# A change to a kernel

A Trainium2 kernel in Tile. Each change is traced through the code before it is run; then its result is given, and at the end why.

## The inputs

From the reference program:

~~~python
D_MODEL = 1024
BATCH = 1
SEQ = 256
DEPTH = 2
CTX_LEN = 256
GRID_W = 64
EPS = 1e-6
A_HEADS = 4
A_QK = 128
A_V = 256
A_WIDTH = A_HEADS * A_V
A_CHUNK = 64
F_BIAS_LO = 3.0
F_BIAS_HI = 6.0
B_HEADS = 8
B_QK = 64
B_V = 128
B_WIDTH = B_HEADS * B_V
B_QBLOCK = 128
ROPE_AXIS_DIM = B_QK // 2
ROPE_THETA = 10000.0
C_GROUPS = 4
C_GROUP_DIM = 256
C_WIDTH = C_GROUPS * C_GROUP_DIM
N_BRANCH = 3
COL_SIZES = (
    A_HEADS * A_QK, A_HEADS * A_QK, A_WIDTH, 4 * A_HEADS, A_WIDTH, A_WIDTH,
    B_HEADS * 2 * B_QK, B_HEADS * 2 * B_QK, B_WIDTH, B_WIDTH,
    C_WIDTH, C_WIDTH,
    N_BRANCH * D_MODEL,
)
D_IN = 2 * A_HEADS * A_QK + 3 * A_WIDTH + 4 * A_HEADS + 4 * B_HEADS * B_QK + 2 * B_WIDTH + 2 * C_WIDTH + N_BRANCH * D_MODEL
kernel_name = "hybrid_mlstm_diffattn_fourier_prefix_block"
_drawn_inputs = setup_inputs
def setup_inputs(seed: int = 0) -> dict:
    key = jax.random.key(seed)
    ks = jax.random.split(key, 24)
    f32 = jnp.float32
    nrm = lambda k, shape, s: jax.random.normal(k, shape, f32) * s
    f_base = jnp.linspace(F_BIAS_LO, F_BIAS_HI, A_HEADS, dtype=f32)
    zeros_h = jnp.zeros((A_HEADS,), f32)
    b_if = jnp.concatenate([zeros_h, f_base, zeros_h, f_base])[None, :] + nrm(ks[8], (DEPTH, 4 * A_HEADS), 0.1)
    return {
        "x": nrm(ks[0], (BATCH, SEQ, D_MODEL), 1.0),
        "c": nrm(ks[1], (BATCH, D_MODEL), 1.0),
        "ctx": nrm(ks[2], (BATCH, CTX_LEN, D_MODEL), 1.0),
        "c_ctx": nrm(ks[3], (D_MODEL,), 1.0),
        "norm_w": 1.0 + nrm(ks[4], (DEPTH, D_MODEL), 0.02),
        "w_ada": nrm(ks[5], (DEPTH, D_MODEL, 3 * D_MODEL), 0.5 * D_MODEL ** -0.5),
        "b_ada": nrm(ks[6], (DEPTH, 3 * D_MODEL), 0.02),
        "w_in": nrm(ks[7], (DEPTH, D_MODEL, D_IN), D_MODEL ** -0.5),
        "b_if": b_if,
        "a_norm_w": 1.0 + nrm(ks[9], (DEPTH, A_WIDTH), 0.02),
        "q_norm_w": 1.0 + nrm(ks[10], (DEPTH, B_QK), 0.02),
        "k_norm_w": 1.0 + nrm(ks[11], (DEPTH, B_QK), 0.02),
        "lambda_q1": nrm(ks[12], (DEPTH, B_QK), 0.1),
        "lambda_k1": nrm(ks[13], (DEPTH, B_QK), 0.1),
        "lambda_q2": nrm(ks[14], (DEPTH, B_QK), 0.1),
        "lambda_k2": nrm(ks[15], (DEPTH, B_QK), 0.1),
        "subln_w": 1.0 + nrm(ks[16], (DEPTH, B_V), 0.02),
        "w_a_out": nrm(ks[17], (DEPTH, A_WIDTH, D_MODEL), A_WIDTH ** -0.5),
        "w_b_out": nrm(ks[18], (DEPTH, B_WIDTH, D_MODEL), B_WIDTH ** -0.5),
        "w_c_out": nrm(ks[19], (DEPTH, C_WIDTH, D_MODEL), C_WIDTH ** -0.5),
        "w_out": nrm(ks[20], (DEPTH, D_MODEL, D_MODEL), D_MODEL ** -0.5),
    }
def setup_inputs(seed=0):
    import zlib
    import numpy as np
    out = dict(_drawn_inputs(seed))
    spreads = {}
    factors = {'norm_w': 8.0,
     'b_ada': 2.995,
     'a_norm_w': 8.0,
     'q_norm_w': 8.0,
     'k_norm_w': 8.0,
     'lambda_q1': 8.0,
     'lambda_k1': 6.671,
     'lambda_q2': 6.597,
     'lambda_k2': 8.0,
     'subln_w': 8.0}
    for name, (base, spread) in spreads.items():
        noise = np.random.default_rng([zlib.crc32(name.encode()), seed]).standard_normal(out[name].shape)
        drawn = base * np.exp(spread * noise) if base else spread * noise
        out[name] = jnp.asarray(drawn.astype(out[name].dtype))
    for name, factor in factors.items():
        out[name] = (out[name] * factor).astype(out[name].dtype)
    return out
~~~

## The kernel

This version passes the check below. Parts that the changes do not touch are left out, as marked.

~~~python
import math
from contextlib import ExitStack
import numpy as np
import concourse.bass as bass
import concourse.tile as tile
from concourse import mybir
from concourse._compat import with_exitstack
F32 = mybir.dt.float32
F32R = mybir.dt.float32r
ACTF = mybir.ActivationFunctionType
ALU = mybir.AluOpType
AX = mybir.AxisListType
# ... lines 13 to 16 left out
DEPTH = 2
KT = 8
O_AQ, O_AK, O_AV, O_AG, O_AO, O_AZ = 0, 512, 1024, 2048, 2064, 3088
O_BQ, O_BK, O_BV, O_BZ = 4112, 5136, 6160, 7184
O_CU, O_CZ, O_MG = 8208, 9232, 10256
NGEN = 28
# ... lines 23 to 28 stand in the diff
    if stream == 0:
        return [(o[0], 0, 256, 0), (o[1], 128 * o[1], 128, 256)]
    return [(o[0], 256, 256, 0), (o[1], 256, 256, 256), (o[2], 256, 256, 512), (o[3], 128 * o[3], 128, 768)]
def shape_constants():
# ... lines 33 to 38 left out
    rows = 256 // 64
    row = np.repeat(np.arange(rows, dtype=np.float32), 64)
    col = np.tile(np.arange(64, dtype=np.float32), rows)
    inv = (np.float32(10000.0) ** (-np.arange(0, 32, 2, dtype=np.float32) / np.float32(32))).astype(np.float32)
    ar = (row[:, None] * inv).astype(np.float32)
    ac = (col[:, None] * inv).astype(np.float32)
    cr, sr, cc, sc = np.cos(ar), np.sin(ar), np.cos(ac), np.sin(ac)
# ... lines 46 to 59 left out
def hybrid_kernel(ctx: ExitStack, tc: tile.TileContext, t):
    nc = tc.nc
    x_in, ctx_in, out = t["x"], t["ctx"], t["out"]
    const = ctx.enter_context(tc.tile_pool(name="const", bufs=1))
    wp = ctx.enter_context(tc.tile_pool(name="wp", bufs=1))
    gp = ctx.enter_context(tc.tile_pool(name="gp", bufs=1))
    sp = ctx.enter_context(tc.tile_pool(name="sp", bufs=1))
    pp = ctx.enter_context(tc.tile_pool(name="pp", bufs=1, space=PSUM))
# ... lines 68 to 73 stand in the diff
    def ctile(shape, dt, tag):
        return const.tile(shape, dt, tag=tag, name=nm(tag))
    def gen(shape, dt, name):
        return gp.tile(shape, dt, tag="g", name=nm(name), bufs=NGEN)
    def small(shape, tag, bufs=2, dt=F32):
        return sp.tile(shape, dt, tag=tag, name=nm(tag), bufs=bufs)
    def ps_main():
        return pp.tile([128, 512], F32, tag="pm", name=nm("pm"), bufs=MAINB)
    def ps_side():
        return pp.tile([128, 512], F32, tag="ps", name=nm("ps"), bufs=SIDEB)
    def ps_two():
        return pp.tile([128, 2, 512], F32, tag="p2", name=nm("p2"), bufs=TWOB)
    def f32(ap):
        return ap.bitcast(F32)
    def mm(o, a, b, start, stop):
        nc.tensor.matmul(out=o, lhsT=a, rhs=b, start=start, stop=stop)
    def split(src, hi, lo, scale=None):
        if scale is None:
            nc.scalar.copy(hi, src)
            nc.vector.tensor_tensor(lo, src, f32(hi), op=ALU.subtract)
        else:
            nc.scalar.activation(out=hi, in_=src, func=ACTF.Copy, scale=scale)
            nc.vector.scalar_tensor_tensor(lo, src, scale, f32(hi), op0=ALU.mult, op1=ALU.subtract)
# ... lines 97 to 101 left out
    selb = misc[:, 514:770].rearrange("p (j b) -> p j b", j=2)
# ... lines 103 to 108 left out
    xt = {}
    def load_x(i):
        xt[i] = gen([128, 1024], F32, "xt")
        src = ctx_in if i < 2 else x_in
        r0 = 128 * (i % 2)
# ... lines 114 to 158 left out
        nc.gpsimd.tensor_tensor(ss, ss, chalf.to_broadcast(shape), op=ALU.pow)
    def layer_params(l):
        p = {}
        lamt = gen([128, 4, 64], F32, "lamt")
        for i, n in enumerate(("lambda_q1", "lambda_k1", "lambda_q2", "lambda_k2")):
            nc.gpsimd.dma_start(out=lamt[:, i, :], in_=t[n][l:l + 1, :].to_broadcast([128, 64]))
        pr = gen([128, 2, 64], F32, "lampr")
        nc.vector.tensor_tensor(pr, lamt[:, 0:4:2, :], lamt[:, 1:4:2, :], op=ALU.mult)
        ls = small([128, 2], "lams", 1)
        nc.vector.tensor_reduce(ls, pr, axis=AX.X, op=ALU.add)
        nc.scalar.activation(out=ls, in_=ls, func=ACTF.Exp)
        nlam = small([128, 1], "nlam", 2)
        nc.vector.scalar_tensor_tensor(nlam, ls[:, 1:2], lam_init[l], ls[:, 0:1], op0=ALU.subtract, op1=ALU.subtract)
        p["nlam"] = nlam
        for i, n in enumerate(("q_norm_w", "k_norm_w")):
            wb = small([128, 64], f"wb{i}", 1)
            nc.gpsimd.dma_start(out=wb, in_=t[n][l:l + 1, :].to_broadcast([128, 64]))
            cw = small([128, 2, 64], f"cw{i}", 1)
            nc.vector.tensor_tensor(cw, ropet[:, :, 0:64], wb.unsqueeze(1).to_broadcast([128, 2, 64]), op=ALU.mult)
            sw = small([128, 2, 64], f"sw{i}", 1)
            wv = wb.rearrange("p (a h f) -> p a h f", a=2, h=2)
            rv = ropet[:, :, 64:128].rearrange("p t (a h f) -> p t a h f", a=2, h=2)
            sv = sw.rearrange("p t (a h f) -> p t a h f", a=2, h=2)
            for tt in range(2):
                for hh in range(2):
                    nc.vector.tensor_tensor(sv[:, tt, :, hh, :], rv[:, tt, :, hh, :], wv[:, :, 1 - hh, :], op=ALU.mult)
            p["qk"[i]] = (wb, cw, sw)
        bcol = small([128, 1], "bcol", 2)
        nc.vector.memset(bcol, 0.0)
        for src, dst in ((0, 0), (1, 64), (2, 32), (3, 96)):
            nc.gpsimd.dma_start(out=bcol[dst:dst + 4, :],
# ... lines 190 to 207 stand in the diff
            mm(ps[32 * g:32 * g + 32, :], sct[:, k, :], raws[k // 2][:, k % 2, :], k < 4, k >= 4 and g > 0)
        mm(ps[0:32, :], bsel, brow, False, True)
        nc.scalar.copy(dst, ps)
    abt = {}
    def ada_cols(l, piece, rows, pc):
        for b in range(4):
            blk = 4 * piece + b
            mm(pc[:, 2 * blk:2 * blk + 2], rows[:, 128 * b:128 * (b + 1)], sel, True, True)
    def ada_finish(l, pc):
        ab = small([128, 2, 8, 2], "ab", 2)
        pv = pc[:, 0:32].rearrange("p (w k j) -> p w k j", w=2, j=2)
        nc.vector.tensor_copy(ab[:, 1], pv[:, 0])
        nc.vector.scalar_tensor_tensor(ab[:, 0], pv[:, 1], 1.0, nwcol[:, l, :].unsqueeze(2).to_broadcast([128, 8, 2]),
                                       op0=ALU.add, op1=ALU.mult)
        abt[l] = ab
# ... lines 223 to 232 stand in the diff
            nc.vector.tensor_copy(acc[:, 8 * p:8 * p + 8], pc[:, 8 * p:8 * p + 8])
        ada_finish(l, acc)
    grow = {}
    def ada_gate_gen(l):
# ... lines 237 to 253 stand in the diff
    def norm_stats(xtile):
        junk = gen([128, 1024], F32, "junk")
        ss = small([128, 1], "nss", 4)
        nc.scalar.activation(out=junk, in_=xtile, func=ACTF.Square, accum_out=ss)
        rstd_of(ss, D, [128, 1])
        nc.vector.tensor_scalar(junk, xtile, ss, None, op0=ALU.mult)
        return junk
    def norm_apply(l, i, src, base):
        ab = abt[l]
        st = 0 if i < 2 else 1
# ... lines 264 to 272 stand in the diff
        for k in range(4):
            nc.tensor.transpose(v[:, k, :], xs[:, 128 * (4 * b + k):128 * (4 * b + k + 1)], ident)
        return v
    plan = []
    made = {}
    emitted = {"raw": 0, "split": 0}
    def emit_raw(i):
        r = wp.tile([128, 4, 256], F32, tag="raw", name=nm("raw"), bufs=RAWB)
        p, srcs = plan[i]
# ... lines 282 to 286 left out
    def emit_split(i):
        r = made[i]
        h = wp.tile([128, 4, 256], F32R, tag="wh", name=nm("wh"), bufs=WB)
        lo = wp.tile([128, 4, 256], F32R, tag="wl", name=nm("wl"), bufs=WB)
        split(r, h, lo)
        made[i] = (h, lo)
    def prefetch(i):
        while emitted["split"] < min(i + WB, len(plan)):
            while emitted["raw"] < min(emitted["split"] + RAWB, len(plan)):
                emit_raw(emitted["raw"])
                emitted["raw"] += 1
            emit_split(emitted["split"])
            emitted["split"] += 1
    cursor = [0]
    def next_piece():
        i = cursor[0]
        cursor[0] += 1
        prefetch(i)
        return made.pop(i)
    def wcols(w, *cols):
        srcs = [(w[:, c:c + n], n) for c, n in cols]
        plan.append((0, srcs))
        plan.append((1, srcs))
    def three(o, a, b, first, last):
        (ah, al), (bh, bl) = a, b
        mm(o, ah, bh, first, False)
        mm(o, ah, bl, False, False)
        mm(o, al, bh, False, last)
    def hslice(kt, t0, n):
        return hTh[:, kt, t0:t0 + n], hTl[:, kt, t0:t0 + n]
    def fm_chunk(rhs, evac, ntok):
        if isinstance(ntok, int):
            ntok = (ntok, ntok)
        shared = sum(ntok) <= 512
        if shared:
            b = ps_main()
            outs = [b[:, 0:ntok[0]], b[:, ntok[0]:ntok[0] + ntok[1]]]
        else:
            outs = [None, None]
        for p in range(2):
            wh, wl = next_piece()
            for u in range(2):
                if outs[u] is None:
                    outs[u] = ps_main()[:, 0:ntok[u]]
                for k in range(4):
# ... lines 332 to 358 stand in the diff
        rec = {"g": g, "due": clock[0], "done": False}
        side.append(rec)
        return rec
# ... lines 362 to 373 left out
    def run(g):
        for ns in g:
            tick(ns)
    def drain(recs):
        for r in recs:
            while not r["done"]:
                step(r)
    def hrhs(t0, n):
        return lambda u, kt: hslice(kt, t0, n)
    def hlhs(kt, i):
        return hTh[:, kt, 128 * i:128 * i + 128], hTl[:, kt, 128 * i:128 * i + 128]
    def layer(l, P):
        last = l == DEPTH - 1
        T0 = 256 if last else 0
        NTOK = 512 - T0
        TILES = [2, 3] if last else [0, 1, 2, 3]
        NTL = len(TILES)
        w_in = t["w_in"][l]
        ST = {}
# ... lines 393 to 411 left out
        def gates_side():
# ... lines 413 to 430 left out
            def cum(p, rev, o, src, init):
                n = src.shape[-1]
                if rev:
                    o, src = o[:, ::-1], src[:, ::-1]
                scan(o, cones[p, :].to_broadcast([32, n]), src, init, op0=ALU.mult, op1=ALU.add)
            for p, d in ((F, 0), (B, 1)):
                pc = {q[0]: q for q in a_parts(d, 0)}
                for st, t0, n, o in a_parts(d, 1):
                    init = 0.0
                    if st in pc:
                        _, c0, cn, co = pc[st]
# ... lines 442 to 461 left out
            ecol = small([128, 4, 64], "ecol", 1)
            for src, dst, ex in ((at, acol, False), (m, ecol, True)):
                ps = ps_side()
                v = ps[:, 0:256].rearrange("p (i c) -> p i c", c=64)
                for i in range(4):
                    nc.tensor.transpose(v[:, i, :], src[:, 128 * i:128 * i + 128], ident[0:64, 0:64])
                if ex:
                    nc.scalar.activation(out=dst, in_=v, func=ACTF.Exp, scale=-1.0)
                else:
                    nc.vector.tensor_copy(dst, v)
            ST["acol"], ST["ecol"] = acol, ecol
        def a_proj(h):
            s = {}
            vh = gen([128, 4, 258], F32R, "vh")
            vl = gen([128, 4, 258], F32R, "vl")
            s["v"] = (vh, vl)
            nc.scalar.copy(vh[:, :, 256:258], ones_pair.unsqueeze(1).to_broadcast([128, 4, 2]))
# ... lines 479 to 485 stand in the diff
            qkh = gen([128, 2, 512], F32R, "qkh")
            qkl = gen([128, 2, 512], F32R, "qkl")
            s["qk"] = (qkh, qkl)
            def ev(u, ps):
                if u == 0:
                    split(ps, qkh[:, 0, 0:NTOK], qkl[:, 0, 0:NTOK])
                else:
                    split(ps, qkh[:, 1, :], qkl[:, 1, :], scale=128.0 ** -0.5)
            def rhs(u, kt):
                return hslice(kt, T0, NTOK) if u == 0 else hslice(kt, 0, 512)
            yield from fm_chunk(rhs, ev, (NTOK, 512))
            ST[h] = s
            s["rec"] = launch(a_side(h))
            G = gen([128, 2, NTOK], F32, "Ga")
            to = gen([128, 2, NTOK], F32, "to")
            def evo(u, ps):
                nc.scalar.activation(out=to[:, u, :], in_=ps, func=ACTF.Tanh, scale=0.5)
            yield from fm_chunk(hrhs(T0, NTOK), evo, NTOK)
            def evz(u, ps):
                nc.scalar.activation(out=G[:, u, :], in_=ps, func=ACTF.Tanh, scale=0.5)
                nc.vector.scalar_tensor_tensor(G[:, u, :], G[:, u, :], 1.0, ps, op0=ALU.add, op1=ALU.mult)
                nc.vector.scalar_tensor_tensor(G[:, u, :], to[:, u, :], 1.0, G[:, u, :], op0=ALU.add, op1=ALU.mult)
            yield from fm_chunk(hrhs(T0, NTOK), evz, NTOK)
            s["G"] = G
        ones_pair = misc[:, 384:386]
        def a_side(h):
            s = ST[h]
            (qkh, qkl), (vh, vl) = s["qk"], s["v"]
            while "acol" not in ST:
                yield 1000
            acol, ecol, dR = ST["acol"], ST["ecol"], ST["dR"]
            def load_R(z, d):
                Rt = gen([128, 896], F32, "Rb")
                o, n = (0, 384) if z == 0 else (384, 896)
# ... lines 520 to 526 stand in the diff
                ps = ps_side()
                three(ps[:, 0:NTOK], (qkh[:, 1, 128 * j:128 * j + 128], qkl[:, 1, 128 * j:128 * j + 128]),
                      (qkh[:, 0, 0:NTOK], qkl[:, 0, 0:NTOK]), True, True)
                nc.scalar.copy(S[j // 2][:, j % 2, T0:512], ps[:, 0:NTOK])
                if j in TILES:
                    c = 128 * j - T0
                    nc.vector.tensor_tensor(Sd[:, j], ps[:, c:c + 128].unsqueeze(1).to_broadcast([128, 2, 128]), mask,
                                            op=ALU.mult)
# ... lines 535 to 547 stand in the diff
                nc.scalar.activation(out=R[:, 0:n], in_=R[:, 0:n], func=ACTF.Exp)
                where = {}
                for st, t0, w, o in parts:
                    for b in range(t0 // 128, (t0 + w) // 128):
                        where[st, b] = o + 128 * b - t0
                    cuts = sorted({t0, t0 + w} | {c for c in (128 * st, 128 * st + 128) if t0 <= c <= t0 + w})
                    for c0, c1 in zip(cuts, cuts[1:]):
                        src = Sd[:, st, d, :] if c0 == 128 * st else S[st // 2][:, st % 2, c0:c1]
                        r = R[:, o + c0 - t0:o + c1 - t0]
# ... lines 557 to 585 stand in the diff
                nc.scalar.activation(out=junk, in_=H[:, i, :], func=ACTF.Square, accum_out=hs[:, i:i + 1])
            i0 = TILES[0]
            rstd_of(hs[:, i0:4], 256, [128, NTL])
            for i in TILES:
                nc.vector.tensor_scalar(H[:, i, :], H[:, i, :], hs[:, i:i + 1], None, op0=ALU.mult)
            while "G" not in s:
                yield 2500
            yield 5000
            for dh in range(2):
                ps = ps_side()
                for q, i in enumerate(TILES):
                    nc.tensor.transpose(ps[:, 128 * q:128 * q + 128], H[:, i, 128 * dh:128 * dh + 128], ident)
                g = s["G"][:, dh, :]
                b = 8 * l + 2 * h + dh
                nc.vector.scalar_tensor_tensor(g, ps[:, 0:NTOK], awcol[:, b:b + 1], g, op0=ALU.mult, op1=ALU.mult)
                yield 1500
            ST["ya"][h] = s["G"]
        def b_proj(g):
# ... lines 604 to 613 left out
            def evv(a, pr, ps):
# ... lines 615 to 627 left out
        def rope(X, nt, wts, has_ctx):
# ... lines 629 to 633 left out
            tmp = gen([128, 2, 256], F32, "rtmp")
# ... lines 635 to 644 left out
        def b_side(g):
# ... lines 646 to 648 left out
            st = small([128, 32], "bst", 2)
# ... lines 650 to 678 left out
            def softmax(hd, i, p2, n):
                c0 = 4 * i + 2 * hd
                mx = small([128, 2], "mx", 2)
                nc.vector.tensor_reduce(mx, p2[:, :, 0:n], axis=AX.X, op=ALU.max)
                nc.vector.tensor_tensor(mx, mx, qsc[:, 1, c0:c0 + 2], op=ALU.mult)
                Pt = gen([128, 2, 512], F32, "Pt")
                ll = small([128, 2], "ll", 2)
                for m_ in range(2):
                    nc.scalar.activation(out=Pt[:, m_, 0:n], in_=p2[:, m_, 0:n], func=ACTF.Exp,
                                         scale=qsc[:, 0, c0 + m_:c0 + m_ + 1], bias=mx[:, m_:m_ + 1],
                                         accum_out=ll[:, m_:m_ + 1])
                nc.vector.reciprocal(ll, ll)
                nc.vector.tensor_tensor(ll[:, 1:2], ll[:, 1:2], P["nlam"], op=ALU.mult)
                nc.vector.tensor_scalar(Pt[:, 1, 0:n], Pt[:, 1, 0:n], ll[:, 1:2], None, op0=ALU.mult)
                nc.vector.scalar_tensor_tensor(Pt[:, 0, 0:n], Pt[:, 0, 0:n], ll[:, 0:1], Pt[:, 1, 0:n],
                                               op0=ALU.mult, op1=ALU.add)
                return Pt
            def w_transpose(Pt, n):
                ps = ps_side()
                for k in range(n // 128):
                    nc.tensor.transpose(ps[:, 128 * k:128 * k + 128], Pt[:, 0, 128 * k:128 * k + 128], ident)
                W = gen([128, 2, 512], F32R, "W")
                split(ps[:, 0:n], W[:, 0, 0:n], W[:, 1, 0:n])
                return W
            def pv(hd, i, W, n):
                ps = ps_side()
                nk = n // 128
                for k in range(nk):
                    for z in range(2):
                        mm(ps[:, 0:256], W[:, z, 128 * k:128 * k + 128], vt[hd][:, k, :], k == 0 and z == 0,
                           k == nk - 1 and z == 1)
                o = O[:, i, hd, :]
# ... lines 711 to 726 stand in the diff
                    p2 = ps_two()
                    for z, (a, b) in enumerate(((0, 0), (0, 1), (1, 0))):
# ... lines 729 to 740 stand in the diff
            nc.vector.tensor_tensor(ov, ov, os_.unsqueeze(2).to_broadcast([128, NTL * 2, 128]), op=ALU.mult)
            while "G" not in s:
                yield 2500
            yield 2000
            for hd in range(2):
                ps = ps_side()
                for i in range(NTL):
                    nc.tensor.transpose(ps[:, 128 * i:128 * i + 128], O[:, i, hd, :], ident)
                gg = s["G"][:, hd, :]
                nc.vector.scalar_tensor_tensor(gg, ps[:, 0:NTOK], slcol[:, l:l + 1], gg, op0=ALU.mult, op1=ALU.mult)
                yield 1500
            ST["yb"][g] = s["G"]
# ... lines 753 to 768 left out
        def c_side(g):
# ... lines 770 to 793 left out
            for eh in range(2):
# ... lines 795 to 805 left out
                nc.scalar.copy(Qs, pq[1])
                nc.vector.tensor_tensor(Y[:, :, 0:129], pq[0], Qs, op=ALU.subtract)
                nc.vector.tensor_tensor(Y[:, :, 255:128:-1], pq[0][:, :, 1:128], Qs[:, :, 1:128], op=ALU.add)
                gg = s["G"][:, eh, :].rearrange("p (s m) -> p s m", s=ns)
                nc.vector.tensor_tensor(gg, Y, gg, op=ALU.mult)
                yield 3000
            ST["yc"][g] = s["G"]
        yacc = {}
        def merge(br, key, first, final):
            ys = {}
            def split_y(q):
                ys[q] = (gen([128, 2, NTOK], F32R, "yh"), gen([128, 2, NTOK], F32R, "yl"))
                split(ST[key].pop(q), ys[q][0], ys[q][1])
            for dd in range(4):
                tt = gen([128, 2, NTOK], F32, "mt")
# ... lines 821 to 828 stand in the diff
                if final:
                    yfin[dd] = (gen([128, 2, NTOK], F32R, "yfh"), gen([128, 2, NTOK], F32R, "yfl"))
                def evz(u, ps, tt=tt, dd=dd):
                    if first:
                        nc.vector.scalar_tensor_tensor(yacc[dd][:, u, :], tt[:, u, :], 1.0, ps, op0=ALU.add, op1=ALU.mult)
                        return
                    nc.vector.scalar_tensor_tensor(tt[:, u, :], tt[:, u, :], 1.0, ps, op0=ALU.add, op1=ALU.mult)
                    nc.vector.tensor_tensor(yacc[dd][:, u, :], yacc[dd][:, u, :], tt[:, u, :], op=ALU.add)
                    if final:
                        split(yacc[dd][:, u, :], yfin[dd][0][:, u, :], yfin[dd][1][:, u, :])
                def rhs(u, kt):
                    yh, yl = ys[kt // 2]
                    return yh[:, kt % 2, :], yl[:, kt % 2, :]
                yield from fm_chunk(rhs, evz, NTOK)
# ... lines 843 to 849 stand in the diff
                return yh[:, kt % 2, c:c + 128], yl[:, kt % 2, c:c + 128]
# ... lines 851 to 877 stand in the diff
        for kind, i in order[l]:
            if kind == "A":
                wcols(w, (O_AV + 256 * i, 256))
                wcols(w, (O_AQ + 128 * i, 128), (O_AK + 128 * i, 128))
                wcols(w, (O_AO + 256 * i, 256))
                wcols(w, (O_AZ + 256 * i, 256))
            elif kind == "B":
                for o in (O_BQ, O_BK, O_BV, O_BZ):
                    wcols(w, (o + 256 * i, 256))
            elif kind == "C":
                for o in (O_CU, O_CZ):
                    wcols(w, (o + 256 * i, 256))
            elif kind == "M":
                wx = t[("w_a_out", "w_b_out", "w_c_out")[i]][l]
                for dd in range(4):
# ... lines 893 to 931 stand in the diff
            run(L["a_proj"](i))
        elif kind == "B":
            run(L["b_proj"](i))
        elif kind == "C":
            run(L["c_proj"](i))
        elif kind == "M":
            if i == 0:
                drain([ST[h]["rec"] for h in range(4)])
            else:
                drain([ST["bc"[i - 1], g]["rec"] for g in range(4)])
# ... lines 942 to 966 stand in the diff
        if (kind, i) == ("M", 2):
            recs.append(launch(ada_gate_gen(1)))
        if kind == "W":
            drain(recs)
        do(L, kind, i)
_INS = ["x", "c", "ctx", "c_ctx", "norm_w", "w_ada", "b_ada", "w_in", "b_if", "a_norm_w", "q_norm_w", "k_norm_w",
        "lambda_q1", "lambda_k1", "lambda_q2", "lambda_k2", "subln_w", "w_a_out", "w_b_out", "w_c_out", "w_out"]
def kernel(**inputs):
    import concourse.bacc as bacc
    from concourse.bass_utils import run_bass_kernel_spmd
# ... lines 977 to 980 left out
    for n, a in given.items():
# ... lines 982 to 988 left out
~~~

## The check

Each version is built for the chip and then run in the instruction-level simulator with its race detector on. The run must end, and the outputs must be finite and agree with the reference within bounds. A version can fail by a data race, a semaphore race, a deadlock, NaN or inf, wrong values, a read of memory that it has not written, or a refusal by the build. The simulator fills memory that was never written with NaN and refuses most reads of bytes that still belong to an earlier tile. Tile gives a tile its slot at its first write; tiles of one tag take their slots in the order in which the code first writes them, while other ready work may be reordered; a deadlock over slots is found when the kernel is built.

## Change 1, to the kernel above

~~~diff
--- before.py
+++ after.py
@@ -23,6 +23,8 @@
 MAINB, TWOB, SIDEB = 2, 2, 2
 RAWB, WB = 4, 3
 ACTIVE = 2
+AD = ((4000, 1500), (2500, 1200))
+BD = ((1500, 1200, 1300, 1300), (1500, 1200, 1300, 1300))
 S_ORDER = ((0, 1, 2, 3), (1, 0, 3, 2))
 def a_parts(d, stream):
     o = S_ORDER[d]
@@ -68,6 +70,7 @@
     dp = ctx.enter_context(tc.tile_pool(name="dp", bufs=1, space=DRAM))
     ctx.enter_context(tc.manual_schedule())
     uid = [0]
+    normers = []
     def nm(s):
         uid[0] += 1
         return f"{s}_{uid[0]}"
@@ -190,18 +193,19 @@
                                 in_=t["b_if"][l, 4 * src:4 * src + 4].rearrange("(a o) -> a o", o=1))
         p["bcol"] = bcol
         return p
-    def ada_rows(l, piece):
+    def ada_rows(l, piece, dma):
+        brow = gen([32, 512], F32, "brow")
+        nc.vector.memset(brow, 0.0)
+        nc.gpsimd.dma_start(out=brow[0:1, :], in_=t["b_ada"][l:l + 1, 512 * piece:512 * (piece + 1)])
         raws = []
         for q in range(4):
             r = gen([128, 2, 512], F32, "adaw")
-            nc.sync.dma_start(out=r, in_=t["w_ada"][l, 256 * q:256 * (q + 1), 512 * piece:512 * (piece + 1)]
-                              .rearrange("(k p) f -> p k f", p=128))
+            dma(out=r, in_=t["w_ada"][l, 256 * q:256 * (q + 1), 512 * piece:512 * (piece + 1)]
+                .rearrange("(k p) f -> p k f", p=128))
             raws.append(r)
-        return raws
-    def ada_mm(l, piece, raws, dst):
-        brow = gen([32, 512], F32, "brow")
-        nc.vector.memset(brow, 0.0)
-        nc.gpsimd.dma_start(out=brow[0:1, :], in_=t["b_ada"][l:l + 1, 512 * piece:512 * (piece + 1)])
+        return raws, brow
+    def ada_mm(rows, dst):
+        raws, brow = rows
         ps = ps_side()
         for k in range(KT):
             g = k % 4
@@ -223,10 +227,10 @@
     def ada_gen(l, pieces):
         acc = small([128, 32], "adac", 1)
         for p in pieces:
-            raws = ada_rows(l, p)
-            yield 8000
+            raws = ada_rows(l, p, nc.gpsimd.dma_start)
+            yield 12000
             rows = gen([128, 512], F32, "adar")
-            ada_mm(l, p, raws, rows)
+            ada_mm(raws, rows)
             yield 2500
             pc = ps_side()
             ada_cols(l, p, rows, pc)
@@ -237,17 +241,15 @@
         rg = gen([128, 1024], F32, "grow")
         grow[l] = rg
         for p in (4, 5):
-            raws = ada_rows(l, p)
-            yield 8000
-            ada_mm(l, p, raws, rg[:, 512 * (p - 4):512 * (p - 3)])
+            raws = ada_rows(l, p, nc.gpsimd.dma_start)
+            yield 12000
+            ada_mm(raws, rg[:, 512 * (p - 4):512 * (p - 3)])
             yield 2500
-    def gate_bc(l, c0, streams):
-        gb = small([128, 2, 256], "gb", 1)
+    def gate_bc(l, c0, stm):
+        gb = small([128, 256], "gb", 2)
         ps = ps_side()
-        for j in streams:
-            mm(ps[:, 256 * j:256 * j + 256], selb[:, j, :], grow[l][:, c0:c0 + 256], True, True)
-        lo = streams[0]
-        nc.scalar.copy(gb[:, lo:2, :], ps[:, 256 * lo:512].rearrange("p (j f) -> p j f", f=256))
+        mm(ps[:, 0:256], selb[:, stm, :], grow[l][:, c0:c0 + 256], True, True)
+        nc.scalar.copy(gb, ps[:, 0:256])
         return gb
     hTh = const.tile([128, KT, 512], F32R, tag="hTh", name="hTh")
     hTl = const.tile([128, KT, 512], F32R, tag="hTl", name="hTl")
@@ -264,9 +266,16 @@
         tmp = gen([128, 4, 128], F32, "ntmp")
         for k in range(4):
             kk = base + k
-            nc.vector.tensor_scalar(tmp[:, k, :], src[:, k, :], ab[:, 0, kk, st:st + 1], ab[:, 1, kk, st:st + 1],
-                                    op0=ALU.mult, op1=ALU.add)
-        split(tmp, hTh[:, base:base + 4, 128 * i:128 * i + 128], hTl[:, base:base + 4, 128 * i:128 * i + 128])
+            if k == 0:
+                nc.scalar.activation(out=tmp[:, k, :], in_=src[:, k, :], func=ACTF.Identity,
+                                     scale=ab[:, 0, kk, st:st + 1], bias=ab[:, 1, kk, st:st + 1])
+            else:
+                nc.vector.tensor_scalar(tmp[:, k, :], src[:, k, :], ab[:, 0, kk, st:st + 1], ab[:, 1, kk, st:st + 1],
+                                        op0=ALU.mult, op1=ALU.add)
+        hi = hTh[:, base:base + 4, 128 * i:128 * i + 128]
+        nc.scalar.copy(hi, tmp)
+        return lambda: nc.vector.tensor_tensor(hTl[:, base:base + 4, 128 * i:128 * i + 128], tmp, f32(hi),
+                                               op=ALU.subtract)
     def transpose_half(xs, b):
         ps = ps_side()
         v = ps.rearrange("p (k n) -> p k n", k=4)
@@ -332,27 +341,39 @@
                     three(outs[u], (wh[:, k, 128 * u:128 * u + 128], wl[:, k, 128 * u:128 * u + 128]),
                           rhs(u, 4 * p + k), p == 0 and k == 0 and not (shared and u == 1),
                           p == 1 and k == 3 and (u == 1 or not shared))
+                    if k < 3:
+                        yield 3 * (ntok[u] / 2.4 + 3)
                 if p == 1 and not shared:
                     evac(u, outs[u])
-                yield 12 * (ntok[u] / 2.4 + 3)
+                yield 3 * (ntok[u] / 2.4 + 3)
         if shared:
             for u in range(2):
                 evac(u, outs[u])
-    def tm_chunk(lhs, tiles, evac):
+    def tm_chunk(lhs, tiles, evac, by_pair=False, between=None):
         pairs = [tiles[i:i + 2] for i in range(0, len(tiles), 2)]
         outs = [None] * len(pairs)
-        for p in range(2):
-            wh, wl = next_piece()
-            for a, pr in enumerate(pairs):
-                if outs[a] is None:
-                    outs[a] = ps_main().rearrange("p (t f) -> p t f", t=2)
-                for b, i in enumerate(pr):
-                    for k in range(4):
-                        three(outs[a][:, b, :], lhs(4 * p + k, i), (wh[:, k, :], wl[:, k, :]),
-                              p == 0 and k == 0 and b == 0, p == 1 and k == 3 and b == len(pr) - 1)
-                    if p == 1 and b == len(pr) - 1:
+        w = {}
+        if by_pair:
+            w = {p: next_piece() for p in range(2)}
+            todo = [(p, a) for a in range(len(pairs)) for p in range(2)]
+        else:
+            todo = [(p, a) for p in range(2) for a in range(len(pairs))]
+        for q, (p, a) in enumerate(todo):
+            if between and q == 2:
+                drain(between)
+            if p not in w:
+                w[p] = next_piece()
+            wh, wl = w[p]
+            pr = pairs[a]
+            if outs[a] is None:
+                outs[a] = ps_main().rearrange("p (t f) -> p t f", t=2)
+            for b, i in enumerate(pr):
+                for k in range(4):
+                    three(outs[a][:, b, :], lhs(4 * p + k, i), (wh[:, k, :], wl[:, k, :]),
+                          p == 0 and k == 0 and b == 0, p == 1 and k == 3 and b == len(pr) - 1)
+                    if k == 3 and p == 1 and b == len(pr) - 1:
                         evac(a, pr, outs[a])
-                    yield 12 * 115
+                    yield 3 * 110
     side = []
     clock = [0.0]
     def launch(g):
@@ -479,7 +500,10 @@
             nc.scalar.copy(vl[:, :, 256:258], zero128[:, 0:2].unsqueeze(1).to_broadcast([128, 4, 2]))
             def evv(a, pr, ps):
                 split(ps, vh[:, pr[0]:pr[0] + 2, 0:256], vl[:, pr[0]:pr[0] + 2, 0:256])
-            yield from tm_chunk(hlhs, [0, 1, 2, 3], evv)
+            if l and h == 0:
+                yield from tm_chunk(hlhs, [0, 1, 2, 3], evv, by_pair=True, between=normers)
+            else:
+                yield from tm_chunk(hlhs, [0, 1, 2, 3], evv)
             if h == 0:
                 yield from gates_main()
                 launch(gates_side())
@@ -520,7 +544,7 @@
                 nc.gpsimd.dma_start(out=Rt[:, 0:n], in_=dR[4 * d + h:4 * d + h + 1, o:o + n].to_broadcast([128, n]))
                 return Rt
             units = [(z, d) for z in ((1,) if last else (0, 1)) for d in range(2)]
-            Rn = load_R(*units[0])
+            Rn = {0: load_R(*units[0])}
             S = [gen([128, 2, 512], F32, "S") for _ in range(2)]
             Sd = gen([128, 4, 2, 128], F32, "Sd")
             for j in range(4):
@@ -535,13 +559,14 @@
                 yield 2000
             H = gen([128, 4, 256], F32, "H")
             rr = small([128, 2, 4, 1], "rr", 2)
-            for ui, (z, d) in enumerate(units):
+            def weigh(ui):
+                z, d = units[ui]
                 parts = a_parts(d, z)
                 n = (384, 896)[z]
                 col = 32 * d + h
-                R = Rn
+                R = Rn.pop(ui)
                 if ui + 1 < len(units):
-                    Rn = load_R(*units[ui + 1])
+                    Rn[ui + 1] = load_R(*units[ui + 1])
                 for st, t0, w, o in parts:
                     nc.vector.tensor_scalar(R[:, o:o + w], R[:, o:o + w], acol[:, st, col:col + 1], 0.0,
                                             op0=ALU.add, op1=ALU.min)
@@ -557,29 +582,36 @@
                         nc.vector.tensor_tensor(r, r, src, op=ALU.mult)
                 Ah, Al = gen([128, 896], F32R, "Ah"), gen([128, 896], F32R, "Al")
                 split(R[:, 0:n], Ah[:, 0:n], Al[:, 0:n])
-                yield 5000
-                den = small([128, 4, 1], "den", 2)
-                tiles = (2 * z, 2 * z + 1)
-                pss = []
-                for i in tiles:
-                    ps = ps_side()
-                    ss = [q[0] for q in parts if (q[0], i) in where]
-                    for q, st in enumerate(ss):
-                        o = where[st, i]
-                        three(ps[:, 0:258], (Ah[:, o:o + 128], Al[:, o:o + 128]), (vh[:, st, :], vl[:, st, :]),
-                              q == 0, q == len(ss) - 1)
-                    pss.append(ps)
-                for i, ps in zip(tiles, pss):
-                    r = rr[:, d, i, :]
-                    nc.vector.tensor_copy(den[:, i, :], ps[:, 256:257])
-                    nc.vector.scalar_tensor_tensor(r, den[:, i, :], -1.0, den[:, i, :], op0=ALU.mult, op1=ALU.max)
-                    nc.vector.tensor_tensor(r, r, ecol[:, i, col:col + 1], op=ALU.max)
-                    nc.vector.reciprocal(r, r)
-                    if d == 0:
-                        nc.scalar.activation(out=H[:, i, :], in_=ps[:, 0:256], func=ACTF.Copy, scale=r)
-                    else:
-                        nc.vector.scalar_tensor_tensor(H[:, i, :], ps[:, 0:256], r, H[:, i, :], op0=ALU.mult, op1=ALU.add)
-                yield 2500
+                return Ah, Al, where
+            def weighted_sum(ui, Ah, Al, where, i):
+                z, d = units[ui]
+                col = 32 * d + h
+                ps = ps_side()
+                ss = [q[0] for q in a_parts(d, z) if (q[0], i) in where]
+                for q, st in enumerate(ss):
+                    o = where[st, i]
+                    three(ps[:, 0:258], (Ah[:, o:o + 128], Al[:, o:o + 128]), (vh[:, st, :], vl[:, st, :]),
+                          q == 0, q == len(ss) - 1)
+                r = rr[:, d, i, :]
+                nc.vector.tensor_copy(den[:, i, :], ps[:, 256:257])
+                nc.vector.scalar_tensor_tensor(r, den[:, i, :], -1.0, den[:, i, :], op0=ALU.mult, op1=ALU.max)
+                nc.vector.tensor_tensor(r, r, ecol[:, i, col:col + 1], op=ALU.max)
+                nc.vector.reciprocal(r, r)
+                if d == 0:
+                    nc.scalar.activation(out=H[:, i, :], in_=ps[:, 0:256], func=ACTF.Copy, scale=r)
+                else:
+                    nc.vector.scalar_tensor_tensor(H[:, i, :], ps[:, 0:256], r, H[:, i, :], op0=ALU.mult, op1=ALU.add)
+            den = small([128, 4, 1], "den", 2)
+            nxt = weigh(0)
+            yield AD[l][0]
+            for ui in range(len(units)):
+                now = nxt
+                if ui + 1 < len(units):
+                    nxt = weigh(ui + 1)
+                    yield AD[l][0]
+                for i in (2 * units[ui][0], 2 * units[ui][0] + 1):
+                    weighted_sum(ui, *now, i)
+                    yield AD[l][1]
             hs = small([128, 4], "hs", 2)
             junk = small([128, 256], "junk", 1)
             for i in TILES:
@@ -711,16 +743,21 @@
                 nc.scalar.copy(o, ps[:, 0:128])
                 nc.vector.tensor_tensor(o, o, ps[:, 128:256], op=ALU.add)
                 nc.scalar.activation(out=junk, in_=o, func=ACTF.Square, accum_out=os_[:, 2 * i + hd:2 * i + hd + 1])
-            prev = None
             items = [(hd, i) for hd in range(2) for i in range(NTL)]
-            for it in items + [None]:
+            pend = []
+            LAG = 2
+            for it in items + [None] * LAG:
+                cur = None
                 if it is not None and it[1] == 0:
                     hd = it[0]
                     kT = qk_transpose(K, 4, 512, "kT")
+                    yield BD[l][0]
                     qT = qk_transpose(Q, NTL, NTOK, "qT")
-                    yield 2500
-                if prev is not None:
-                    W = w_transpose(prev[2], prev[3])
+                    yield BD[l][0]
+                if len(pend) == LAG or it is None and pend:
+                    cur = pend.pop(0)
+                    W = w_transpose(cur[2], cur[3])
+                    yield BD[l][1]
                 if it is not None:
                     hd, i = it
                     n = 256 if TILES[i] < 2 else 512
@@ -729,12 +766,11 @@
                         for m_ in range(2):
                             r = slice(64 * m_, 64 * m_ + 64)
                             mm(p2[:, m_, 0:n], qT[r, a, 128 * i:128 * i + 128], kT[r, b, 0:n], z == 0, z == 2)
-                if prev is not None:
-                    pv(prev[0], prev[1], W, prev[3])
-                if it is not None:
-                    Pt = softmax(hd, i, p2, n)
-                    prev = (hd, i, Pt, n)
-                yield 2500
+                    pend.append((hd, i, softmax(hd, i, p2, n), n))
+                    yield BD[l][2]
+                if cur is not None:
+                    pv(cur[0], cur[1], W, cur[3])
+                    yield BD[l][3]
             rstd_of(os_, 128, [128, NTL * 2])
             yield 4000
             ov = O.rearrange("p t h f -> p (t h) f")
@@ -821,8 +857,8 @@
                 def evm(u, ps, tt=tt):
                     nc.scalar.activation(out=tt[:, u, :], in_=ps, func=ACTF.Tanh, scale=0.5)
                 for q, ns in enumerate(fm_chunk(hrhs(T0, NTOK), evm, NTOK)):
-                    if dd == 0:
-                        split_y(q)
+                    if dd == 0 and q % 3 == 0 and q < 12:
+                        split_y(q // 3)
                     yield ns
                 if first:
                     yacc[dd] = gen([128, 2, NTOK], F32, "yacc")
@@ -843,7 +879,7 @@
         yfin = {}
         ST["ya"], ST["yb"], ST["yc"] = {}, {}, {}
         xn = {}
-        def w_out_main():
+        def w_out_main(after):
             def lhs(kt, i):
                 yh, yl = yfin[kt // 2]
                 c = 128 * i - T0
@@ -851,27 +887,27 @@
             if not last:
                 for i in TILES:
                     xn[i] = gen([128, 1024], F32, "xn")
-            for cc in range(4):
+            for stm, cc in [(a, b) for a in ((1,) if last else (0, 1)) for b in range(4)]:
                 c0 = 256 * cc
-                gb = gate_bc(l, c0, (1,) if last else (0, 1))
+                gb = gate_bc(l, c0, stm)
+                tl = (2 * stm, 2 * stm + 1)
                 if not last:
-                    xr = gen([128, 4, 256], F32, "xr")
-                    for i in range(4):
-                        src = ctx_in if i < 2 else x_in
-                        r0 = 128 * (i % 2)
-                        nc.scalar.dma_start(out=xr[:, i, :], in_=src[0, r0:r0 + 128, c0:c0 + 256])
+                    xr = gen([128, 2, 256], F32, "xr")
+                    nc.scalar.dma_start(out=xr, in_=(ctx_in, x_in)[stm][0, :, c0:c0 + 256]
+                                        .rearrange("(b p) f -> p b f", p=128))
                 def ev(a, pr, ps):
-                    stt = 1 if last else a
                     tmp = gen([128, 2, 256], F32, "wtmp")
-                    nc.vector.tensor_tensor(tmp, ps, gb[:, stt, :].unsqueeze(1).to_broadcast([128, 2, 256]), op=ALU.mult)
+                    nc.vector.tensor_tensor(tmp, ps, gb.unsqueeze(1).to_broadcast([128, 2, 256]), op=ALU.mult)
                     for b, i in enumerate(pr):
-                        res = xt[i][:, c0:c0 + 256] if last else xr[:, i, :]
+                        res = xt[i][:, c0:c0 + 256] if last else xr[:, b, :]
                         dst = tmp[:, b, :] if last else xn[i][:, c0:c0 + 256]
                         nc.vector.tensor_tensor(dst, tmp[:, b, :], res, op=ALU.add)
                     if last:
                         for b, i in enumerate(pr):
                             nc.sync.dma_start(out=out[0, 128 * (i - 2):128 * (i - 1), c0:c0 + 256], in_=tmp[:, b, :])
-                yield from tm_chunk(lhs, TILES, ev)
+                yield from tm_chunk(lhs, tl, ev)
+                if cc == 3 and after:
+                    after(stm)
         return dict(a_proj=a_proj, b_proj=b_proj, c_proj=c_proj, merge=merge, w_out=w_out_main, ST=ST, xn=xn)
     def plan_layer(l):
         w = t["w_in"][l]
@@ -893,39 +929,40 @@
                     wcols(w, (O_MG + 1024 * i + 256 * dd, 256))
                     wcols(wx, (256 * dd, 256))
             elif kind == "W":
-                for cc in range(4):
-                    wcols(t["w_out"][l], (256 * cc, 256))
+                for cc in range(4 if l == DEPTH - 1 else 8):
+                    wcols(t["w_out"][l], (256 * (cc % 4), 256))
     base = [("A", 0), ("A", 1), ("A", 2), ("A", 3), ("B", 0), ("M", 0), ("B", 1), ("B", 2), ("B", 3),
             ("C", 0), ("C", 1), ("C", 2), ("C", 3), ("M", 1), ("M", 2), ("W", 0)]
     order = [base, base]
     for l in range(DEPTH):
         plan_layer(l)
-    raws = {p: ada_rows(0, p) for p in (2, 3)}
-    xs = {}
+    raws = {p: ada_rows(0, p, nc.sync.dma_start) for p in (2, 3, 0)}
     xT = {}
     for i in range(4):
-        xs[i] = norm_stats(xt[i])
+        xs = norm_stats(xt[i])
         xt[i] = None
         xT[i] = gen([128, 8, 128], F32, "xT")
         for b in range(2):
-            v = transpose_half(xs[i], b)
-            nc.scalar.copy(xT[i][:, 4 * b:4 * b + 4, :], v)
+            nc.scalar.copy(xT[i][:, 4 * b:4 * b + 4, :], transpose_half(xs, b))
+    raws[1] = ada_rows(0, 1, nc.sync.dma_start)
+    P = layer_params(0)
     acc0 = small([128, 32], "adac", 1)
     for p in (2, 3, 0, 1):
         rows = gen([128, 512], F32, "adar")
-        ada_mm(0, p, raws.pop(p), rows)
-        if p >= 2:
-            raws[p - 2] = ada_rows(0, p - 2)
+        ada_mm(raws.pop(p), rows)
         pc = ps_side()
         ada_cols(0, p, rows, pc)
         nc.vector.tensor_copy(acc0[:, 8 * p:8 * p + 8], pc[:, 8 * p:8 * p + 8])
     ada_finish(0, acc0)
-    P = layer_params(0)
+    prev = None
     for i in range(4):
         for b in range(2):
-            norm_apply(0, i, xT[i][:, 4 * b:4 * b + 4, :], 4 * b)
+            f = norm_apply(0, i, xT[i][:, 4 * b:4 * b + 4, :], 4 * b)
+            if prev:
+                prev()
+            prev = f
+    prev()
     L = layer(0, P)
-    ST = L["ST"]
     def do(L, kind, i):
         ST = L["ST"]
         if kind == "A":
@@ -942,25 +979,41 @@
             mo = L["morder"]
             run(L["merge"](i, ("ya", "yb", "yc")[i], mo.index(i) == 0, mo.index(i) == 2))
         else:
-            run(L["w_out"]())
+            run(L["w_out"](L.get("after")))
+    def next_norm(stm):
+        xn = L["xn"]
+        tl = (2 * stm, 2 * stm + 1)
+        def g():
+            xs = {}
+            for i in tl:
+                xs[i] = norm_stats(xn[i])
+            yield 2500 if stm == 0 else 0
+            prev = None
+            for i in tl:
+                for b in range(2):
+                    f = norm_apply(1, i, transpose_half(xs[i], b), 4 * b)
+                    if prev:
+                        prev()
+                    prev = f
+                    yield 600 if stm == 0 else 0
+            prev()
+        normers.append(launch(g()))
+    L["after"] = next_norm
     L["morder"] = [0, 1, 2]
     recs = []
+    P1 = None
     for kind, i in order[0]:
         if (kind, i) == ("M", 2):
             recs.append(launch(ada_gate_gen(0)))
             recs.append(launch(ada_gen(1, (2, 3, 0, 1))))
         if kind == "W":
             drain(recs)
+            P1 = layer_params(1)
         do(L, kind, i)
-    P = layer_params(1)
-    for i in range(4):
-        xs = norm_stats(L["xn"][i])
-        for b in range(2):
-            v = transpose_half(xs, b)
-            norm_apply(1, i, v, 4 * b)
-        if i >= 2:
-            xt[i] = L["xn"][i]
-    L = layer(1, P)
+    drain(normers[:1])
+    for i in (2, 3):
+        xt[i] = L["xn"][i]
+    L = layer(1, P1)
     L["morder"] = [0, 1, 2]
     recs = []
     for kind, i in order[1]:
~~~

### Trace

1. The hunks, in order.
   - AD and BD give yield times only. `normers = []` is a Python list.
   - `ada_rows` now also makes `brow` (tag "g") and takes the DMA function; `ada_mm` takes the pair.
   - `gate_bc` makes one [128,256] "gb" per stream, with two buffers.
   - `norm_apply` moves block k=0 to ScalarE and returns the low-part subtraction as a closure.
   - `fm_chunk` and `tm_chunk` yield more finely; `tm_chunk` gains `by_pair` and `between`.
   - `a_proj` of layer 1, head 0 uses both.
   - `a_side` is split into `weigh` and `weighted_sum`.
   - `b_side` lags by two items.
   - `merge` calls `split_y` on every third yield.
   - `w_out_main` goes stream by stream and the plan has 8 chunks for layer 0.
   - The prologue is reordered, and layer 1's norm becomes two side generators.

2. Ada rows. `brow` is memset on VectorE and its row 0 is then written by a DMA; both are tracked by Tile, and `mm(ps[0:32, :], bsel, brow, False, True)` reads it afterwards. `ada_gen` and `ada_gate_gen` both pass a pair to `ada_mm(raws, ...)`. `raws = {p: ada_rows(...) for p in (2, 3, 0)}` plus `raws[1]` covers the loop over (2, 3, 0, 1).

3. Prologue slots of tag "g", 28 in all. Three pieces take 3 x (4+1) = 15 and `xt` takes 4, so 19. In each trip `junk` and `xT` are added and one `xt` goes: at most 21. After the loop there are 15 + 4 `xT` = 19; piece 1 brings 24, `lamt` and `lampr` 26, `adar` 27. That stays within 28, and every tile held is read by later code that can proceed.

4. `gate_bc`. The output is `ps[:, 0:256]`, one bank, start and stop both true. `gb` is 1 KiB times 2, the same 2 KiB as before. `gb.unsqueeze(1).to_broadcast([128, 2, 256])` matches the pair's [128,2,256]. Each chunk makes one gb, read by its own evacuation, so two buffers rotate safely.

5. `norm_apply`. ScalarE computes func(scale * in + bias), and the Trainium skill's ScalarE page allows per-partition pointer operands for both. Both slices are [128,1] and the source is a PSUM or SBUF tile. Is any low half lost? The closure is called on the next trip and once after the loop in both uses; `prev()` after the last covers the eighth (or fourth) half. `tmp` and `hi` are locals of each call, so closures do not share them.

6. `fm_chunk`. With k<3 there are three yields and then one more, so 4 per (p,u), 16 in all. `q % 3 == 0 and q < 12` gives q = 0, 3, 6, 9, hence `split_y(0..3)` once each, all before the second chunk reads `ys`. The open accumulation group has its own "pm" tile; side work uses "ps" and "p2" tiles, so no `first_mm` clears its bank.

7. `tm_chunk` in normal mode. `todo` is (0,0),(0,1),(1,0),(1,1); pieces are fetched on first use as before. Start is true at p=0, k=0, b=0 only, and evacuation comes once, after the last k of the last b. For `w_out` there is one pair, so `todo` is (0,0),(1,0).

8. `by_pair`. `w = {p: next_piece() for p in range(2)}` calls `prefetch(c)` and then `prefetch(c+1)`. The first splits up to c+2 and the second splits c+3. Tags "wh" and "wl" have WB = 3 slots, so c+3 needs the slot of piece c, whose readers are all written later in the code. Is this a deadlock? The split of c+3 waits for the matmuls (0,0) and (0,1) that read c. The second of these needs `hTh` of tiles 2 and 3, written by `nc.scalar.copy(hi, tmp)` in the drained normer, later in code order on ScalarE.

9. If ScalarE's order were strictly code order, that closes a cycle: split c+3, matmul (0,1), copy of `hi`, split c+3. The check's text orders only first writes within one tag and lets other ready work go ahead. The copies of `hi` go to a constant tile, and `ntmp` and `junk` are tag "g"; neither is ordered behind "wh". So matmuls (0,0) and (1,0), the first evacuation, the norm and (0,1) can all be scheduled, which frees c. The raw of c+7 merely waits for split c+3. What `tc.manual_schedule()` does to this freedom is not printed; this remains the main risk.

10. The data under `by_pair`. Tiles 0 and 1 are read at q = 0, 1, and `drain(normers[:1])` makes sure beforehand that stream 0 is finished. At q == 2 `drain(between)` makes sure that stream 1 is finished before `lhs` of tiles 2 and 3. No generator is inside a step at that point in code order. `normers` then holds both records.

11. `w_out_main`. Layer 0 runs 2 x 4 chunks of 2 pieces, and the plan has `range(8)` with `256 * (cc % 4)`: same order. Layer 1 runs 4. `xr` is [128,2,256] from 256 rows as "(b p) f -> p b f", matching block b. `after(stm)` launches after cc == 3, when `xn` of both tiles is complete. `abt[1]` exists, since `drain(recs)` comes before W. Layer 0's readers of `hTh` precede W, and Tile orders the overwrite. `xt[2], xt[3]` are taken from `xn` after the run, before layer 1 reads them. `L.get("after")` is None in layer 1.

12. `layer_params(1)` before W reuses one-buffer "cw", "sw" and "wb". Their readers are layer 0's B generators, drained before M 1 and M 2, so the slots free. "g" in W: 8 `yfin`, 1 `grow`, 4 `xn`, at most 2 `xr`, 2 `wtmp`, 2 `junk`, 2 `ntmp`: 21.

13. `a_side`. `Rn.pop(ui)` finds key 0 from the start and key ui+1 set by the preceding `weigh`. `den` is bound before the first call. For d = 0 `H` is written and for d = 1 added; units go (z,0),(z,1), so the write is first. `now` is kept while `weigh(ui+1)` fills new `Ah`, `Al`: two more "g" tiles per side. Could 28 slots run out? The total depends on the tick code, which is left out; no sum can be formed. Each PSUM side tile is read in the same step it is filled.

14. `b_side`. Items 0 and 1 pop nothing, item 2 pops item 0, and the two trailing Nones pop the last two: all items get a `pv`. At the head change `kT`, `qT` are replaced, but pending items need only `Pt` and `vt[hd]`. `it is None and pend` binds as intended. One more `Pt` per side is live; p2 is consumed in the step that fills it.

15. No wrong index, stale read or illegal operand was found. The riskiest new access is the split of c+3 into the slot of piece c; it is closed only by the freedom to run `nc.scalar.copy(hi, tmp)` ahead of it. The "g" total in the A and B phases is the second risk. Both would show as a slot deadlock at build. The forecast is a pass, with deadlock as the alternative.

Verdict before the run: it passes the check (chance of passing: 62 in 100).

### Result

The version deadlocked.

~~~text
DeadlockException: Deadlock detected!
Tile wh_1389_9320 (needed by I-9322, InstTensorCopy from kernel.py::95) is waiting for a slot of tag 'wh' of pool 'wp' (bufs=3); all of that tag's slots are held by wh_1376_9245, wh_1380_9276, wh_1386_9314.
If the tiles on a line above must be live at the same time, raise bufs= for their tag or give some of them another tag.
  line 1038, in kernel: with tile.TileContext(nc) as tc:
~~~

## Trying a fix

Step 8 of the trace found this fault. The message asks for `wh_1389_9320`, the split of piece c+3, while `wh_1376_9245`, `wh_1380_9276` and `wh_1386_9314` (c, c+1, c+2) fill bufs=3. The repair tried here takes piece c+1 without splitting c+3 before the drained normer.

~~~diff
--- before.py
+++ after.py
@@ -355,5 +355,6 @@
         w = {}
         if by_pair:
-            w = {p: next_piece() for p in range(2)}
+            w = {0: next_piece(), 1: made.pop(cursor[0])}
+            cursor[0] += 1
             todo = [(p, a) for a in range(len(pairs)) for p in range(2)]
         else:
~~~

The first call already splits pieces c to c+2, so `made.pop(cursor[0])` finds c+1 as a finished pair. Piece c+3 is now split at the next `next_piece()`, after every matmul on c and the drained copies of `hi` are written, so its wait points backwards. Piece order is unchanged. The remaining risk is the "g" total of 28 in layer 1, where two `xt` tiles stay live beside the added `Ah`, `Al` and `Pt`; a pass is more likely. Chance of passing: 77 in 100.

The patched version passed the check.

The pass bears out that splitting piece c+3 this early made the fault; it does not show that the "g" total is safe in other orders, and the patched version was not run on a chip. The forecast's "already splits pieces c to c+2" is loose: that call adds only c+2, since c and c+1 were split before. The patch cures the fault for the check and keeps `by_pair`. It gives up splitting c+3 during those matmuls.

## Why change 1 failed

The deciding rule is that a write waiting for a slot must not stand, in an order that the scheduler keeps, ahead of work that the slot's last reader needs. It comes from the code and the message; that ScalarE's order closes the cycle is likely, not named by the message. Before the change, `wh, wl = next_piece()` for p = 1 came after every matmul of p = 0 was written, so the freeing reads preceded the split.

On a chip. The build stops while the instructions are being ordered, so no program exists and nothing reaches a chip.

The trace in hindsight. Step 9 went wrong. Step 8 had the links and step 9's first sentence named the cycle. Step 9 then dismissed it with "The check's text orders only first writes within one tag and lets other ready work go ahead", taking permission to reorder ("may be reordered") as a promise that ScalarE work written later would pass a blocked copy. The printed `ctx.enter_context(tc.manual_schedule())` was noted, then left as a remaining risk. Counting live pieces settles the need: c, c+1, c+2 and c+3 are four for three slots, and (0,1) is written after `drain(between)`.

The "g" total named as second risk did not show: the patched version leaves that tag alone and passes.

To carry over. When a change fetches several prefetched pieces before using the first, count pieces held plus pieces prefetched against the tag's slots, and do not rely on the scheduler letting later-written work overtake a write that waits for a slot.
